# One transformer layer with dilated attention, mLSTM, MLP and gated embedding

A Trainium2 kernel in Tile, and a series of changes to it. Each change is traced through the code, then its result is given.

The kernel keeps activations transposed as [128, 1024] tiles and multiplies float32 values as a high and a low float32r part, in three matmuls through `mm3` or two in `attention`. An attention phase projects queries, keys and values, runs four pairs of attention heads, and stages attention outputs and mLSTM operands in DRAM tiles. A second phase runs the four mLSTM heads two at a time in two passes of `g` and starts the output projection into the `h` tiles. The tail finishes that projection and runs the MLP in eight groups, the gated embedding and the final norm. All semaphores and slots come from the framework, which follows tile reads and writes, so what the author controls is pool sizes, tags and code order.

## The inputs

The reference program's inputs, by name, type and shape:

~~~text
x: float32 [1, 1024, 1024]
p: float32 [1, 1, 1024, 256]
norm_mix_g: float32 [1, 1024]
w_in: float32 [1, 1024, 3592]
conv_w: float32 [1, 4, 1024]
conv_b: float32 [1, 1024]
gate_b: float32 [1, 8]
mlstm_norm_g: float32 [1, 512]
w_out: float32 [1, 1024, 1024]
norm_mlp_g: float32 [1, 1024]
w_up: float32 [1, 1024, 4096]
w_down: float32 [1, 4096, 1024]
norm_ple_g: float32 [1, 1024]
w_ple_gate: float32 [1, 1024, 1024]
w_ple: float32 [1, 256, 1024]
final_norm_g: float32 [1024]
~~~

## The kernel

This version passes the check below.

~~~python
import math
from contextlib import ExitStack
import numpy as np
import concourse.bass as bass
import concourse.tile as tile
from concourse import mybir
from concourse._compat import with_exitstack
F32 = mybir.dt.float32
F32R = mybir.dt.float32r
AF = mybir.ActivationFunctionType
ALU = mybir.AluOpType
PSUM = bass.MemoryType.PSUM
DRAM = bass.MemoryType.DRAM
P = 128
D = 1024
T = 1024
KT = D // P
CH = 512
NCH = T // CH
NB = T // P
AH, AHD = 8, 64
MH, MHD = 4, 128
FF = 4096
PLE = 256
EPS = 1e-6
THETA = 500000.0
PATTERNS = ((128, 1), (512, 4), (2048, 16))
LOW = -1.0e38
C_GMIX, C_GMLP, C_GPLE, C_GFIN = 0, 8, 16, 24
C_CW = 32
C_CB = 64
C_MG = 72
C_GB = 76
NCOL = 80
@with_exitstack
def layer_kernel(ctx, tc, xT, wqk, wv, wgate, wmv, wmqk, wmo, wout, wup, wdown, wpg, wple, pT,
                 cols, cosT, sinT, biasT, identT, maskT, outT):
    nc = tc.nc
    V, S, G, PE = nc.vector, nc.scalar, nc.gpsimd, nc.tensor
    const = ctx.enter_context(tc.tile_pool(name="const", bufs=1))
    act = ctx.enter_context(tc.tile_pool(name="act", bufs=8))
    op = ctx.enter_context(tc.tile_pool(name="op", bufs=16))
    wp = ctx.enter_context(tc.tile_pool(name="wp", bufs=3))
    dram = ctx.enter_context(tc.tile_pool(name="dram", bufs=1, space=DRAM))
    def pair(name, dt=F32R):
        t = act.tile([P, 2, T], dt, name=name, tag="act")
        return t[:, 0], t[:, 1]
    def unit(name, dt=F32R):
        return op.tile([P, T], dt, name=name, tag="op")
    ident = const.tile([P, P], F32, name="ident")
    col = const.tile([P, NCOL], F32, name="col")
    nc.sync.dma_start(col, cols)
    ones = const.tile([P, 1], F32, name="ones")
    V.memset(ones, 1.0)
    mhalf = const.tile([P, NB], F32, name="mhalf")
    V.memset(mhalf, -0.5)
    def load_w(src, name, n=KT * P, eng=V):
        raw = wp.tile([P, KT * P], F32, name=name + "_r", tag="wr", bufs=2)
        nc.sync.dma_start(raw[:, :n], src)
        hi = wp.tile([P, KT * P], F32R, name=name + "_h", tag="wh")
        lo = wp.tile([P, KT * P], F32R, name=name + "_l", tag="wl")
        S.copy(hi[:, :n], raw[:, :n])
        eng.tensor_tensor(lo[:, :n], raw[:, :n], hi.bitcast(F32)[:, :n], op=ALU.subtract)
        return hi, lo
    def split(hl, src, scale=None):
        hi, lo = hl
        if scale is None:
            S.copy(hi, src)
            V.tensor_tensor(lo, src, hi.bitcast(F32), op=ALU.subtract)
        else:
            S.activation(hi, src, AF.Copy, scale=scale)
            V.scalar_tensor_tensor(lo, src, scale, hi.bitcast(F32), op0=ALU.mult, op1=ALU.subtract)
        return hl
    def mm3(ps, wh, wl, xh, xl, start, stop):
        PE.matmul(ps, wh, xh, start=start, stop=False)
        PE.matmul(ps, wh, xl, start=False, stop=False)
        PE.matmul(ps, wl, xh, start=False, stop=stop)
    def proj_chunk(pool, w, acts, evac, name, c, kt_w=P, m=P, off=0):
        wh, wl = w
        n = len(acts)
        ps = pool.tile([P, CH], F32, name=name, tag="mm")
        sl = slice(c * CH, (c + 1) * CH)
        for k in range(n):
            o = off + k * kt_w
            mm3(ps[:m], wh[:, o:o + m], wl[:, o:o + m], acts[k][0][:, sl], acts[k][1][:, sl], k == 0, k == n - 1)
        evac(ps, c, sl)
    def proj(*args, **kw):
        for c in range(NCH):
            proj_chunk(*args, c=c, **kw)
    def col_sum(ps, src, off=0, start=True, stop=True, n=NB):
        for j in range(n):
            PE.matmul(ps[:, off + j:off + j + 1], src[:, j * P:(j + 1) * P], ones, start=start,
                      stop=stop and (start or j == n - 1))
    def bcast_rows(ps, c, n=NB):
        for j in range(n):
            PE.transpose(ps[:, j * P:(j + 1) * P], c[:, j:j + 1].to_broadcast([P, P]), ident)
    def rstd_cols(dst, ssum, tmp):
        V.tensor_scalar(tmp, ssum, 1.0 / D, EPS, op0=ALU.mult, op1=ALU.add)
        G.tensor_tensor(dst, tmp, mhalf, op=ALU.pow)
    mixd = dram.tile([4, P, T], F32, name="mixd")
    qkd = dram.tile([2 * MH, P, T], F32, name="qkd")
    vd = dram.tile([2, P, NB, 256], F32, name="vd")
    sgd = dram.tile([MH, P, T], F32, name="sgd")
    arow = dram.tile([32, T], F32, name="arow")
    mix_scope = ExitStack()
    sm = mix_scope.enter_context(tc.tile_pool(name="sm", bufs=4))
    pmm = mix_scope.enter_context(tc.tile_pool(name="pmm", bufs=3, space=PSUM))
    at_scope = ExitStack()
    mp = at_scope.enter_context(tc.tile_pool(name="mp", bufs=2))
    pss = at_scope.enter_context(tc.tile_pool(name="pss", bufs=1, space=PSUM))
    pst = at_scope.enter_context(tc.tile_pool(name="pst", bufs=2, space=PSUM))
    psa = at_scope.enter_context(tc.tile_pool(name="psa", bufs=1, space=PSUM))
    rstdB = sm.tile([P, T], F32, name="rstdB", bufs=1)
    rcol = sm.tile([P, NB], F32, name="rcol", bufs=1)
    Bcol = sm.tile([P, NB, MH], F32, name="Bcol", bufs=1)
    emm = sm.tile([P, NB, MH], F32, name="emm", bufs=1)
    ghalf = sm.tile([P, MH], F32, name="ghalf", bufs=1)
    def temp(name):
        return mp.tile([P, T], F32, name=name, tag="P", bufs=3)
    def half(name):
        return mp.tile([P, CH + 3], F32, name=name, tag="r2", bufs=4)[:, :CH]
    X = []
    w0 = [load_w(wqk[4 * i], "wqk") for i in range(2)]
    ssum = psa.tile([P, CH], F32, name="ssum", tag="a")
    acc = {}
    for k in range(KT):
        xr = unit("xr", F32)
        nc.sync.dma_start(xr, xT[k])
        X.append(split(pair("x"), xr, col[:, C_GMIX + k:C_GMIX + k + 1]))
        S.activation(xr, xr, AF.Square)
        eng = G if k % 2 else V
        if eng in acc:
            eng.tensor_tensor(acc[eng], acc[eng], xr, op=ALU.add)
        else:
            acc[eng] = xr
    V.tensor_tensor(acc[V], acc[V], acc[G], op=ALU.add)
    col_sum(ssum, acc[V])
    nc.sync.dma_start(ident, identT)
    rtmp = sm.tile([P, NB], F32, name="rtmp", bufs=1)
    rstd_cols(rcol, ssum[:, :NB], rtmp)
    bps = pss.tile([P, T], F32, name="bps", tag="s")
    bcast_rows(bps, rcol)
    S.copy(rstdB, bps)
    S.mul(ghalf, col[:, C_MG:C_MG + MH], 0.5)
    biasS = mp.tile([P, T + P], F32, name="biasS", bufs=1)
    cosS = mp.tile([P, T], F32, name="cosS", bufs=1)
    sinS = mp.tile([P, T], F32, name="sinS", bufs=1)
    nc.sync.dma_start(cosS, cosT)
    nc.sync.dma_start(sinS, sinT)
    nc.sync.dma_start(biasS, biasT)
    V.tensor_tensor(cosS, cosS, rstdB, op=ALU.mult)
    V.tensor_tensor(sinS, sinS, rstdB, op=ALU.mult)
    R = 32
    def gates():
        graw, g1, g2, g3 = [unit("g", F32) for _ in range(4)]
        def ev(ps, c, sl):
            V.tensor_tensor(graw[:2 * R, sl], ps[:2 * R], rstdB[:2 * R, sl], op=ALU.mult)
        proj(pmm, load_w(wgate, "gw", KT * 64, G), X, ev, "g", kt_w=64, m=64)
        gb = col[:, C_GB:C_GB + 1]
        fr, t1, m, A, ir = g1[:R], g2[:R], g2[:R], g3[:R], graw[:R]
        S.activation(fr, graw[R:2 * R], AF.Identity, bias=gb[R:2 * R])
        S.activation(ir, ir, AF.Identity, bias=gb[:R])
        V.scalar_tensor_tensor(t1, fr, -1.0, fr, op0=ALU.mult, op1=ALU.max)
        S.activation(t1, t1, AF.Exp, scale=-1.0)
        S.activation(t1, t1, AF.Ln, bias=1.0)
        V.scalar_tensor_tensor(fr, fr, 0.0, t1, op0=ALU.min, op1=ALU.subtract)
        V.tensor_tensor_scan(m, fr, ir, 0.0, op0=ALU.add, op1=ALU.max)
        V.tensor_tensor(ir, ir, m, op=ALU.subtract)
        V.tensor_tensor(fr[:, 1:], fr[:, 1:], m[:, :T - 1], op=ALU.add)
        V.tensor_tensor(fr, fr, m, op=ALU.subtract)
        mk = temp("mk")[:R]
        nc.sync.dma_start(mk, maskT)
        V.tensor_tensor(fr, fr, mk, op=ALU.mult)
        V.tensor_tensor_scan(A, mk, fr, 0.0, op0=ALU.mult, op1=ALU.add)
        nc.sync.dma_start(arow, A)
        V.tensor_tensor(ir, ir, A, op=ALU.subtract)
        bp = psa.tile([P, CH], F32, name="bp", tag="a")
        for kb in range(NB):
            PE.transpose(bp[:, kb * R:(kb + 1) * R], ir[:, kb * P:(kb + 1) * P], ident[:R, :R])
            PE.transpose(bp[:, 256 + kb * R:256 + (kb + 1) * R], m[:, kb * P:(kb + 1) * P], ident[:R, :R])
        for kb in range(NB):
            S.copy(Bcol[:, kb], bp[:, kb * R + kb:kb * R + R:NB])
        S.activation(emm, bp[:, 256:512].rearrange("p (b h k) -> p b h k", b=NB, h=MH)[:, :, :, 0],
                     AF.Exp, scale=-1.0)
    def values(src, evac, name, eng=G):
        w = [load_w(src[i], name, eng=eng) for i in range(2)]
        for tb in range(NB):
            ps = pmm.tile([P, CH], F32, name=name + "p", tag="mm")
            ts = slice(tb * P, (tb + 1) * P)
            for k in range(KT):
                wh, wl = w[k // 4]
                o = (k % 4) * 256
                mm3(ps[:, :256], X[k][0][:, ts], X[k][1][:, ts], wh[:, o:o + 256], wl[:, o:o + 256],
                    k == 0, k == KT - 1)
            evac(ps, tb)
    def attn_values(hf, eng=G):
        VV = [[unit("vv").rearrange("p (b c) -> p b c", c=256) for _ in range(2)] for _ in range(2)]
        def ev(ps, tb):
            r = rcol[:, tb:tb + 1]
            for i in range(2):
                src = ps[:, i * P:(i + 1) * P].rearrange("p (a c) -> p a c", a=2)
                vv = VV[i][tb // 4][:, tb % 4].rearrange("p (u c) -> p u c", c=64)
                hi, lo = vv[:, 0::3], vv[:, 1:3]
                S.activation(hi, src, AF.Copy, scale=r)
                V.scalar_tensor_tensor(lo, src, r, hi.bitcast(F32), op0=ALU.mult, op1=ALU.subtract)
        values(wv[hf], ev, "av", eng)
        return VV
    def rope(ps, sl):
        q, sh = half("q"), half("sh")
        V.stream_shuffle(sh, ps, [i ^ 8 if i < 16 else i for i in range(32)])
        V.tensor_tensor(q, ps, cosS[:, sl], op=ALU.mult)
        G.tensor_tensor(sh, sh, sinS[:, sl], op=ALU.mult)
        V.tensor_tensor(q, q, sh, op=ALU.add)
        return q
    KSC = -1.0 / math.sqrt(AHD)
    def project_qk(p, w=None):
        QS = [unit("qs") for _ in range(2)]
        KD = [unit("kd") for _ in range(2)]
        KL = unit("kl")
        def ev_q(ps, c, sl):
            q = rope(ps, sl)
            S.copy(QS[0][0:64, sl], q[0:64])
            S.copy(QS[1][64:128, sl], q[64:128])
            V.tensor_tensor(QS[0][64:128, sl], q[0:64], QS[0][0:64, sl].bitcast(F32), op=ALU.subtract)
            V.tensor_tensor(QS[1][0:64, sl], q[64:128], QS[1][64:128, sl].bitcast(F32), op=ALU.subtract)
        def ev_k(ps, c, sl):
            q = rope(ps, sl)
            for a in range(2):
                for b in range(2):
                    S.activation(KD[a][b * 64:(b + 1) * 64, sl], q[a * 64:(a + 1) * 64], AF.Copy, scale=KSC)
            for a in range(2):
                r = slice(a * 64, (a + 1) * 64)
                V.scalar_tensor_tensor(KL[r, sl], q[r], KSC, KD[a][r, sl].bitcast(F32),
                                       op0=ALU.mult, op1=ALU.subtract)
        proj(pmm, w[0] if w else load_w(wqk[p], "wq", eng=G), X, ev_q, "q")
        proj(pmm, w[1] if w else load_w(wqk[4 + p], "wk", eng=G), X, ev_k, "k")
        return QS, KD, KL
    def attention(p, VV, qk):
        QS, KD, KL = qk
        for a in range(2):
            hr = slice(a * 64, (a + 1) * 64)
            lr = slice((1 - a) * 64, (2 - a) * 64)
            for j in range(NB // 2):
                nk = (2 * j + 2) * P
                probs = []
                for i in (2 * j, 2 * j + 1):
                    s = pss.tile([P, T], F32, name="s", tag="s")
                    qs = slice(i * P, (i + 1) * P)
                    for o in range(0, nk, CH):
                        ks = slice(o, min(o + CH, nk))
                        PE.matmul(s[:, ks], QS[a][:, qs], KD[a][:, ks], start=True, stop=False)
                        PE.matmul(s[:, ks], QS[a][hr, qs], KL[hr, ks], start=False, stop=True)
                    pr = temp("pr")
                    mn = sm.tile([P, 1], F32, name="mn")
                    b0 = (NB - 1 - i) * P
                    V.tensor_tensor_reduce(pr[:, :nk], s[:, :nk], biasS[:, b0:b0 + nk], 1.0, -2 * LOW,
                                           op0=ALU.add, op1=ALU.min, accum_out=mn)
                    den = sm.tile([P, 1], F32, name="den")
                    S.activation(pr[:, :nk], pr[:, :nk], AF.Exp, scale=-1.0, bias=mn, accum_out=den)
                    V.reciprocal(den, den)
                    S.activation(pr[:, :nk], pr[:, :nk], AF.Copy, scale=den)
                    probs.append(pr)
                av = psa.tile([P, CH], F32, name="av", tag="a")
                nsb = 2 * j + 2
                for s2 in range(nsb // 2):
                    tp = pst.tile([P, 2, 256], F32, name="tp", tag="t")
                    for u in range(2):
                        sb = slice((2 * s2 + u) * P, (2 * s2 + u + 1) * P)
                        for i in range(2):
                            PE.transpose(tp[:, u, i * P:(i + 1) * P], probs[i][:, sb], ident)
                    ph = mp.tile([P, 2, 256], F32R, name="ph", tag="ph")
                    pl = mp.tile([P, 2, 256], F32R, name="pl", tag="pl")
                    split((ph, pl), tp)
                    for u in range(2):
                        vs = VV[s2 // 2][:, 2 * (s2 % 2) + u, a * P:(a + 1) * P]
                        PE.matmul(av[:, :256], vs, ph[:, u], start=s2 == 0 and u == 0, stop=False)
                        PE.matmul(av[:, :256], vs, pl[:, u], start=False, stop=2 * s2 + u == nsb - 1)
                o = half("o")
                S.copy(o[hr, :256], av[lr, :256])
                V.tensor_tensor(o[hr, :256], o[hr, :256], av[hr, :256], op=ALU.add)
                nc.sync.dma_start(mixd[p, hr, 2 * j * P:(2 * j + 2) * P], o[hr, :256])
    def mvalues(hf, stage):
        st = {}
        def ev(ps, tb):
            if tb % 2 == 0:
                st[0] = stage("v")[:, :CH].rearrange("p (b c) -> p b c", b=2)
            S.activation(st[0][:, tb % 2], ps[:, :256], AF.Copy, scale=rcol[:, tb:tb + 1])
            if tb % 2:
                nc.sync.dma_start(vd[hf, :, tb - 1:tb + 1], st[0])
        values(wmv[hf], ev, "mv")
    def conv_silu(ct, stage):
        w = lambda j: col[:, C_CW + ct * 4 + j:C_CW + ct * 4 + j + 1]
        prev = []
        def ev(ps, c, sl):
            x, y = stage("cx"), stage("cy")[:, :CH]
            V.tensor_tensor(x[:, 3:], ps, rstdB[:, sl], op=ALU.mult)
            if c == 0:
                V.memset(x[:, :3], 0.0)
                prev.append(x)
            else:
                V.tensor_copy(x[:, :3], prev[0][:, CH:])
            V.tensor_scalar(y, x[:, 3:], w(3), col[:, C_CB + ct:C_CB + ct + 1], op0=ALU.mult, op1=ALU.add)
            for j in (2, 1, 0):
                V.scalar_tensor_tensor(y, x[:, j:j + CH], w(j), y, op0=ALU.mult, op1=ALU.add)
            t = stage("ct")[:, :CH]
            S.activation(t, y, AF.Tanh, scale=0.5)
            V.scalar_tensor_tensor(y, t, 1.0, y, op0=ALU.add, op1=ALU.mult)
            nc.sync.dma_start(qkd[ct, :, sl], y)
        proj(pmm, load_w(wmqk[ct], "wm", eng=G), X, ev, "m")
    def out_gate(h, stage):
        def ev(ps, c, sl):
            sg = stage("sg")[:, :CH]
            V.tensor_tensor(sg, ps, rstdB[:, sl], op=ALU.mult)
            S.activation(sg, sg, AF.Tanh, scale=0.5)
            V.tensor_scalar(sg, sg, 1.0, ghalf[:, h:h + 1], op0=ALU.add, op1=ALU.mult)
            nc.sync.dma_start(sgd[h, :, sl], sg)
        proj(pmm, load_w(wmo[h], "wo", eng=G), X, ev, "mo")
    def stage(name):
        return mp.tile([P, CH + 3], F32, name=name, tag="r2", bufs=4)
    qk = project_qk(0, w0)
    gates()
    VV = attn_values(0, V)
    attention(0, VV[0], qk)
    qk = project_qk(1)
    conv_silu(0, stage)
    conv_silu(4, stage)
    attention(1, VV[1], qk)
    qk = project_qk(2)
    VV = attn_values(1)
    conv_silu(1, stage)
    conv_silu(5, stage)
    attention(2, VV[0], qk)
    qk = project_qk(3)
    conv_silu(2, stage)
    conv_silu(6, stage)
    attention(3, VV[1], qk)
    conv_silu(3, stage)
    conv_silu(7, stage)
    at_scope.close()
    psst = mix_scope.enter_context(tc.tile_pool(name="psst", bufs=2, space=PSUM, reuse_waits="tile"))
    psn = mix_scope.enter_context(tc.tile_pool(name="psn", bufs=2, space=PSUM, reuse_waits="tile"))
    psf = mix_scope.enter_context(tc.tile_pool(name="psf", bufs=1, space=PSUM, reuse_waits="tile"))
    cp = mix_scope.enter_context(tc.tile_pool(name="cp", bufs=3, reuse_waits="tile"))
    def half(name, bufs=3):
        return cp.tile([P, CH], F32, name=name, bufs=bufs)
    def stage(name):
        return cp.tile([P, CH], F32, name=name, tag="stage", bufs=2)
    def load_split(src, scale, name, dst):
        r = cp.tile([P, T], F32, name="r", bufs=2)
        nc.sync.dma_start(r, src)
        return split(dst, r, scale)
    def mlstm(h, c, q, k, v, out):
        num = psn.tile([P, CH], F32, name="num", tag="n")
        dsum = half("dsum", 2)
        nkb = (c + 1) * CH // P
        for kb in range(nkb):
            t0 = max(kb * P, c * CH)
            n = (c + 1) * CH - t0
            ts, ks = slice(t0, t0 + n), slice(kb * P, (kb + 1) * P)
            st = psst.tile([P, CH], F32, name="st", tag="st")
            mm3(st[:, :n], k[0][:, ks], k[1][:, ks], q[0][:, ts], q[1][:, ts], True, True)
            w = half("w", 4)
            r = h * NB + kb
            nc.sync.dma_start(w[:, :n], arow[r:r + 1, ts].to_broadcast([P, n]))
            if kb * P >= c * CH:
                G.affine_select(w[:, :P], w[:, :P], pattern=[[1, P]], compare_op=ALU.is_ge,
                                fill=2 * LOW, base=0, channel_multiplier=-1)
            S.activation(w[:, :n], w[:, :n], AF.Exp, bias=Bcol[:, kb, h:h + 1])
            V.tensor_tensor(w[:, :n], w[:, :n], st[:, :n], op=ALU.mult)
            if kb == 0:
                G.tensor_copy(dsum, w)
            else:
                G.tensor_tensor(dsum[:, CH - n:], dsum[:, CH - n:], w[:, :n], op=ALU.add)
            ph = cp.tile([P, CH], F32R, name="mph")
            pl = cp.tile([P, CH], F32R, name="mpl")
            split((ph[:, :n], pl[:, :n]), w[:, :n])
            mm3(num[:, CH - n:], v[0][:, ks], v[1][:, ks], ph[:, :n], pl[:, :n], kb == 0, kb == nkb - 1)
        cl = slice(c * CH, (c + 1) * CH)
        sg = half("sgl")
        nc.sync.dma_start(sg, sgd[h, :, cl])
        sq = stage("sq")
        S.activation(sq, num, AF.Square)
        V.tensor_tensor(sg, sg, num, op=ALU.mult)
        nt = CH // P
        fb = psf.tile([P, CH], F32, name="cs", tag="f")
        col_sum(fb, sq, 0, n=nt)
        col_sum(fb, dsum, nt, n=nt)
        c2 = sm.tile([P, 2 * nt], F32, name="c2", bufs=2)
        V.tensor_copy(c2, fb[:, :2 * nt])
        n2, dn = c2[:, :nt], c2[:, nt:]
        V.scalar_tensor_tensor(dn, dn, -1.0, dn, op0=ALU.mult, op1=ALU.max)
        V.tensor_tensor(dn, dn, emm[:, c * nt:(c + 1) * nt, h], op=ALU.max)
        V.tensor_tensor(dn, dn, dn, op=ALU.mult)
        V.tensor_scalar(n2, n2, 1.0 / MHD, None, op0=ALU.mult)
        V.scalar_tensor_tensor(n2, dn, EPS, n2, op0=ALU.mult, op1=ALU.add)
        V.tensor_scalar(n2, n2, 1e-37, None, op0=ALU.max)
        fcol = sm.tile([P, nt], F32, name="fcol", bufs=2)
        G.tensor_tensor(fcol, n2, mhalf[:, :nt], op=ALU.pow)
        fb = psf.tile([P, CH], F32, name="fb", tag="f")
        bcast_rows(fb, fcol, nt)
        V.tensor_tensor(sg, sg, fb, op=ALU.mult)
        split((out[0][:, cl], out[1][:, cl]), sg)
    def operands(h):
        q = load_split(qkd[h], None, "mq", (unit("mq"), unit("mq")))
        k = load_split(qkd[MH + h], 0.25 / math.sqrt(MHD), "mk", (unit("mk"), unit("mk")))
        vv = (unit("mv"), unit("mv"))
        vr = cp.tile([P, NB, P], F32, name="r", bufs=2)
        nc.sync.dma_start(vr, vd[h // 2, :, :, (h % 2) * P:(h % 2 + 1) * P])
        split(vv, vr.rearrange("p b c -> p (b c)"))
        return q, k, vv
    def add_to(k):
        def ev(ps, c, sl):
            V.tensor_tensor(h[k][:, sl], h[k][:, sl], ps, op=ALU.add)
        return ev
    def out_first(k):
        t = unit("h", F32)
        nc.sync.dma_start(t, xT[k])
        h.append(t)
        proj(pmm, load_w(wout[0, k], "wo", KT // 2 * P), mixa, add_to(k), "o")
    h = []
    mvalues(0, stage)
    out_gate(0, stage)
    out_gate(1, stage)
    mixm = [pair("mixm") for _ in range(MH)]
    mixa = []
    for g in range(2):
        ops = [operands(2 * g + i) for i in range(2)]
        for c in range(NCH):
            for i in range(2):
                mlstm(2 * g + i, c, *ops[i], mixm[2 * g + i])
        if g == 0:
            mvalues(1, stage)
            out_gate(2, stage)
            out_gate(3, stage)
            mixa += [load_split(mixd[p], None, "mixa", pair("mixa")) for p in range(4)]
        for k in range(4):
            out_first(4 * g + k)
    mix_scope.close()
    with ExitStack() as tail:
        tl = tail.enter_context(tc.tile_pool(name="tl", bufs=2, reuse_waits="tile"))
        hid = tail.enter_context(tc.tile_pool(name="hid", bufs=4, reuse_waits="tile"))
        pmm = tail.enter_context(tc.tile_pool(name="pmm2", bufs=6, space=PSUM, reuse_waits="tile"))
        psx = tail.enter_context(tc.tile_pool(name="psx", bufs=1, space=PSUM, reuse_waits="tile"))
        rB = tl.tile([P, T], F32, name="rB", bufs=1)
        def ztile(name):
            return tl.tile([P, T], F32, name=name, tag="z")
        def normed(name, k):
            if k < 4:
                t = hid.tile([P, 2, T], F32R, name=name, tag="hid")
                return t[:, 0], t[:, 1]
            return unit(name), unit(name)
        def ssq(state, src):
            sq = ztile("sq") if state is not None else pair("state", F32)[0]
            S.activation(sq, src, AF.Square)
            if state is None:
                return sq
            V.tensor_tensor(state, state, sq, op=ALU.add)
            return state
        def rstd_rows(state):
            cs = psx.tile([P, T], F32, name="cs2", tag="x")
            col_sum(cs, state)
            a = tl.tile([P, NB], F32, name="ra", tag="ra")
            b = tl.tile([P, NB], F32, name="rb", tag="rb")
            rstd_cols(b, cs[:, :NB], a)
            bp = psx.tile([P, T], F32, name="bp2", tag="x")
            bcast_rows(bp, b)
            S.copy(rB, bp)
        def finish(k, state, gcol):
            state = ssq(state, h[k])
            return state, split(normed("hg", k), h[k], col[:, gcol + k:gcol + k + 1])
        state, hg = None, []
        for k in range(KT):
            proj(pmm, load_w(wout[1, k], "wo", KT // 2 * P), mixm, add_to(k), "o")
            state, o = finish(k, state, C_GMLP)
            hg.append(o)
        rstd_rows(state)
        GR = 4
        NG = FF // P // GR
        state, hp = None, []
        for g in range(NG):
            hidden = []
            for f in range(GR):
                z = ztile("z")
                def ev(ps, c, sl):
                    V.scalar_tensor_tensor(z[:, sl], ps, 0.0, rB[:, sl], op0=ALU.max, op1=ALU.mult)
                proj(pmm, load_w(wup[g * GR + f], "wu"), hg, ev, "u")
                S.activation(z, z, AF.Square)
                hidden.append(split(pair("hidden"), z))
            for k2 in range(KT // 2):
                w = load_w(wdown[g, k2], "wd")
                for i in range(2):
                    k = 2 * k2 + i
                    proj(pmm, w, hidden, add_to(k), "d", off=i * GR * P)
                    if g == NG - 1:
                        state, o = finish(k, state, C_GPLE)
                        hp.append(o)
        rstd_rows(state)
        pp = []
        for k in range(PLE // P):
            pr = ztile("pr2")
            nc.sync.dma_start(pr, pT[k])
            pp.append(split(pair("pp"), pr))
        wpl = []
        for k in range(2):
            pr = ztile("wr2")
            nc.sync.dma_start(pr, wple[k])
            wpl.append(split(pair("wpl"), pr))
        gate = {}
        def ev_gate(k):
            def ev(ps, c, sl):
                ga = ztile("ga")[:, :CH]
                V.tensor_tensor(ga, ps, rB[:, sl], op=ALU.mult)
                S.activation(ga, ga, AF.Tanh, scale=0.5)
                gate[k, c] = ga
            return ev
        def ev_emb(k):
            def ev(ps, c, sl):
                ga = gate[k, c]
                V.scalar_tensor_tensor(ga, ga, 1.0, ps, op0=ALU.add, op1=ALU.mult)
                V.scalar_tensor_tensor(h[k][:, sl], ga, 0.5, h[k][:, sl], op0=ALU.mult, op1=ALU.add)
            return ev
        fin = {}
        def embed(w, k, c):
            sl = slice(c * CH, (c + 1) * CH)
            proj_chunk(pmm, w, hp, ev_gate(k), "pg", c)
            proj_chunk(pmm, wpl[k // 4], pp, ev_emb(k), "pl", c, off=(k % 4) * 2 * P)
            if k == 0:
                if c == 0:
                    fin[0], fin[1] = [t[:, :CH] for t in pair("fin", F32)]
                S.activation(fin[c], h[k][:, sl], AF.Square)
            else:
                sq = ztile("sq3")[:, :CH]
                S.activation(sq, h[k][:, sl], AF.Square)
                V.tensor_tensor(fin[c], fin[c], sq, op=ALU.add)
        def final(c):
            nt = CH // P
            sl = slice(c * CH, (c + 1) * CH)
            cs = psx.tile([P, T], F32, name="cs3", tag="x")
            col_sum(cs, fin[c], n=nt)
            a = tl.tile([P, nt], F32, name="ra3", tag="ra")
            b = tl.tile([P, nt], F32, name="rb3", tag="rb")
            V.tensor_scalar(a, cs[:, :nt], 1.0 / D, EPS, op0=ALU.mult, op1=ALU.add)
            G.tensor_tensor(b, a, mhalf[:, :nt], op=ALU.pow)
            bp = psx.tile([P, T], F32, name="bp3", tag="x")
            bcast_rows(bp, b, nt)
            for k in range(KT):
                if k % 4 == 0:
                    o4 = act.tile([P, 4, CH], F32, name="out", tag="act")
                o = o4[:, k % 4]
                V.scalar_tensor_tensor(o, h[k][:, sl], col[:, C_GFIN + k:C_GFIN + k + 1], bp[:, :CH],
                                       op0=ALU.mult, op1=ALU.mult)
                nc.sync.dma_start(outT[k, :, sl], o)
        LATE = 3
        for k in range(KT - LATE):
            w = load_w(wpg[k], "wpg")
            for c in range(NCH):
                embed(w, k, c)
        ws = [load_w(wpg[k], "wpg") for k in range(KT - LATE, KT)]
        for c in range(NCH):
            for i in range(LATE):
                embed(ws[i], KT - LATE + i, c)
            final(c)
def _tables():
    half = AHD // 4 // 2
    inv = np.power(np.float32(THETA), -np.arange(half, dtype=np.float32) / np.float32(half))
    ang = (np.arange(T, dtype=np.float32)[:, None] * inv[None]).astype(np.float32)
    c, s = np.cos(ang).T, np.sin(ang).T
    cosT = np.ones((P, T), np.float32)
    sinT = np.zeros((P, T), np.float32)
    for a in (0, 64):
        cosT[a:a + half], cosT[a + half:a + 2 * half] = c, c
        sinT[a:a + half], sinT[a + half:a + 2 * half] = -s, s
    dist = np.arange(P)[:, None] + (NB - 1) * P - np.arange(T + P)[None]
    mult = np.zeros(dist.shape)
    for w, d in PATTERNS:
        mult += (dist >= 0) & (dist % d == 0) & (dist // d <= w // d)
    bias = np.full(dist.shape, LOW, np.float32)
    bias[mult > 0] = np.log(mult[mult > 0])
    bias = -bias
    mask = (np.arange(T)[None] >= (np.arange(32) % NB)[:, None] * P).astype(np.float32)
    return cosT, sinT, bias.astype(np.float32), np.eye(P, dtype=np.float32), mask
def kernel(**inputs):
    import concourse.bacc as _bacc
    from concourse.bass_utils import run_bass_kernel_spmd as _run
    a = {n: np.asarray(v) for n, v in inputs.items()}
    def tiles(w):
        k, n = w.shape
        return w.reshape(k // P, P, n // P, P).transpose(2, 1, 0, 3).reshape(n // P, P, k)
    def vtiles(w):
        return w.reshape(2, 4, P, 2, 256).transpose(3, 0, 2, 1, 4).reshape(2, 2, P, T)
    def vec(v):
        return v.reshape(-1, P).T
    w_in = a["w_in"][0]
    cols = np.zeros((P, NCOL), np.float32)
    cols[:, C_GMIX:C_GMIX + 8] = vec(a["norm_mix_g"][0])
    cols[:, C_GMLP:C_GMLP + 8] = vec(a["norm_mlp_g"][0])
    cols[:, C_GPLE:C_GPLE + 8] = vec(a["norm_ple_g"][0])
    cols[:, C_GFIN:C_GFIN + 8] = vec(a["final_norm_g"])
    for j in range(4):
        cols[:, C_CW + j:C_CW + 32:4] = vec(a["conv_w"][0, j])
    cols[:, C_CB:C_CB + 8] = vec(a["conv_b"][0])
    cols[:, C_MG:C_MG + 4] = vec(a["mlstm_norm_g"][0])
    cols[:64, C_GB] = np.repeat(a["gate_b"][0], 8)
    wg = np.repeat(w_in[:, 3584:], 8, axis=1).reshape(KT, P, 64).transpose(1, 0, 2).reshape(P, KT * 64)
    wd = a["w_down"][0].reshape(8, 4, P, 4, 2, P).transpose(0, 3, 2, 4, 1, 5).reshape(8, 4, P, 1024)
    wpl = a["w_ple"][0].reshape(2, P, 2, 4, P).transpose(2, 1, 3, 0, 4).reshape(2, P, 1024)
    cosT, sinT, bias, ident, mask = _tables()
    arrays = {
        "xT": a["x"][0].T.reshape(KT, P, T), "wqk": tiles(w_in[:, :1024]), "wv": vtiles(w_in[:, 1024:1536]),
        "wgate": wg, "wmv": vtiles(w_in[:, 2560:3072]), "wmqk": tiles(w_in[:, 1536:2560]),
        "wmo": tiles(w_in[:, 3072:3584]), "wout": np.stack([tiles(a["w_out"][0][i * 512:(i + 1) * 512]) for i in range(2)]), "wup": tiles(a["w_up"][0]),
        "wdown": wd, "wpg": tiles(a["w_ple_gate"][0]), "wple": wpl,
        "pT": a["p"][0, 0].T.reshape(2, P, T), "cols": cols, "cosT": cosT, "sinT": sinT, "biasT": bias,
        "identT": ident, "maskT": mask,
    }
    arrays = {n: np.ascontiguousarray(v) for n, v in arrays.items()}
    nc = _bacc.Bacc("TRN2", target_bir_lowering=False, num_devices=1)
    args = [nc.dram_tensor(n, v.shape, mybir.dt.from_np(v.dtype), kind="ExternalInput").ap()
            for n, v in arrays.items()]
    args.append(nc.dram_tensor("outT", (KT, P, T), F32, kind="ExternalOutput").ap())
    with tile.TileContext(nc) as tc:
        layer_kernel(tc, *args)
    r = _run(nc, [arrays], core_ids=[0])
    out = np.asarray(r.results[0]["outT"]).reshape(D, T)
    return np.ascontiguousarray(out.T).reshape(1, T, D)
~~~

## The check

Each version is built for the chip and then run in the instruction-level simulator with its race detector on. The run must end, and the outputs must be finite and agree with the reference within bounds. A version can fail by a data race (a PSUM bank conflict among them), a semaphore race, a deadlock, NaN or inf, wrong values, a read of memory that it has not written, or a refusal by the build. The simulator fills memory that was never written with NaN and refuses most reads of bytes that still belong to an earlier tile. Tile gives a tile its slot at its first write; tiles of one tag take their slots in the order in which the code first writes them, while other ready work may be reordered; a deadlock over slots is found when the kernel is built.

## Change 1, to the kernel above

~~~diff
--- before.py
+++ after.py
@@ -316,7 +316,7 @@
             nc.sync.dma_start(sgd[h, :, sl], sg)
         proj(pmm, load_w(wmo[h], "wo", eng=G), X, ev, "mo")
     def stage(name):
-        return mp.tile([P, CH + 3], F32, name=name, tag="r2", bufs=4)
+        return mp.tile([P, CH + 3], F32, name=name, tag="stage", bufs=3)
     qk = project_qk(0, w0)
     gates()
     VV = attn_values(0, V)
~~~

The attention-phase `stage` now takes its tiles from a tag of its own, "stage", with three slots, instead of sharing the four "r2" slots with `half`. Two things are to be checked: whether `conv_silu` can hold the first chunk's `cx` until `prev[0][:, CH:]` is read with three slots, and whether `mp` with the added tag fits in SBUF beside the other open pools.

For the first chunk `conv_silu` takes `cx`, `cy` and `ct`, which fill three slots. The second `cx` is written before `V.tensor_copy(x[:, :3], prev[0][:, CH:])` reads the first, so it needs a slot while the first `cx` is held. The first `ct` is last read by `V.scalar_tensor_tensor(y, t, 1.0, y, ...)` and the first `cy` by its store to `qkd`. Neither depends on the second chunk, so both slots come back for the second `cx` and `cy`. The second `ct` takes the first `cx`'s slot after that copy, and three slots suffice.

`half` still owns "r2": four slots of 515 floats, 2060 bytes padded to 2080, or 8.1 KiB. With "P" at 12, `biasS` 4.5, `cosS` and `sinS` 8, `ph` and `pl` 8, `mp` needs 40.6 KiB. Three more slots of 2080 bytes bring it to 46.7.

The page "SBUF — State Buffer" of the Trainium skill leaves 224 − 16 = 208 KiB per partition. `act` takes 64, `op` 64, `wp` 32, `sm` 4.7 and `const` 0.9, in all 165.6. Less than 42.5 KiB remains, so `mp` cannot be placed.

Verdict: the build refuses it.

Result: the version was refused by the build.

~~~text
ValueError: Not enough space for pool "mp" with 46.71875 kb per partition, max_allocated=0 in MemoryType.SB. There was 42.25 kb per partition left
  Pool allocated at kernel.py:109
  line 622, in kernel: layer_kernel(tc, *args)
~~~

## Change 2, to the kernel above

~~~diff
--- before.py
+++ after.py
@@ -39,7 +39,7 @@
     V, S, G, PE = nc.vector, nc.scalar, nc.gpsimd, nc.tensor
     const = ctx.enter_context(tc.tile_pool(name="const", bufs=1))
     act = ctx.enter_context(tc.tile_pool(name="act", bufs=8))
-    op = ctx.enter_context(tc.tile_pool(name="op", bufs=16))
+    op = ctx.enter_context(tc.tile_pool(name="op", bufs=14))
     wp = ctx.enter_context(tc.tile_pool(name="wp", bufs=3))
     dram = ctx.enter_context(tc.tile_pool(name="dram", bufs=1, space=DRAM))
     def pair(name, dt=F32R):
~~~

The `op` pool shrinks from sixteen slots to fourteen, with every user of `unit` left as it was. Two things are to be checked: whether the `h` tiles and the `operands` tiles of the second `g` pass find slots together, and whether the eight `h` tiles and the `normed` tiles for `k` of four and above find slots together in the tail.

Each `out_first` tile `unit("h", F32)` stays live into the tail, and the first pass makes four. The second pass calls `operands` twice before any `mlstm`, six `unit` tiles each. That is 4 + 12 = 16 tiles for fourteen slots: everything up to head 3's two `mk` tiles is placed, and its first `mv` waits.

Only head 2's tiles can free a slot, and their last reads are in `mlstm(2, 1)`. Before it in code order stands `mlstm(3, 0)`, which splits four key blocks into `mph` tiles. Three fill that tag's slots and are freed only by `mm3(num[:, CH - n:], v[0][:, ks], ...)`, which reads the missing `mv`. The fourth `mph` waits, and behind it every `mph` of `mlstm(2, 1)`. The four `w` slots fill too, so the last reads of `q` and `k` are not reached. Head 2 releases nothing and the circle closes.

The tail holds a second fault: eight `h` tiles and four `normed` pairs also make sixteen. It lies behind the second pass, so the first is met first.

Verdict: it deadlocks.

Result: the version deadlocked.

~~~text
DeadlockException: Deadlock detected!
Tile mv_5517 (needed by I-5521, InstTensorCopy from kernel.py::68) is waiting for a slot of tag 'op' of pool 'op' (bufs=14); all of that tag's slots are held by h_5343, h_5379, h_5415, h_5451, mk_5493, mk_5494, mk_5511, mk_5512, mq_5487, mq_5488, mq_5505, mq_5506, mv_5499, mv_5500.
Tile mph_5704 (needed by I-5706, InstTensorCopy from kernel.py::68) is waiting for a slot of tag 'mph' (without tag= or offset=, a tile's tag is its name) of pool 'cp' (bufs=3); all of that tag's slots are held by mph_5647, mph_5666, mph_5685.
Tile w_5797 (needed by I-5798, InstDMACopy from kernel.py::364) is waiting for a slot of tag 'w' (without tag= or offset=, a tile's tag is its name) of pool 'cp' (bufs=4); all of that tag's slots are held by w_5696, w_5749, w_5765, w_5781.
[cut]
~~~

## Change 3, to the kernel above

~~~diff
--- before.py
+++ after.py
@@ -103,10 +103,10 @@
     sgd = dram.tile([MH, P, T], F32, name="sgd")
     arow = dram.tile([32, T], F32, name="arow")
     mix_scope = ExitStack()
+    mp = mix_scope.enter_context(tc.tile_pool(name="mp", bufs=2))
     sm = mix_scope.enter_context(tc.tile_pool(name="sm", bufs=4))
     pmm = mix_scope.enter_context(tc.tile_pool(name="pmm", bufs=3, space=PSUM))
     at_scope = ExitStack()
-    mp = at_scope.enter_context(tc.tile_pool(name="mp", bufs=2))
     pss = at_scope.enter_context(tc.tile_pool(name="pss", bufs=1, space=PSUM))
     pst = at_scope.enter_context(tc.tile_pool(name="pst", bufs=2, space=PSUM))
     psa = at_scope.enter_context(tc.tile_pool(name="psa", bufs=1, space=PSUM))
~~~

The `mp` pool is opened first in `mix_scope` rather than in `at_scope`, so it stays open until `mix_scope.close()`. Two things are to be checked: whether the pools are still opened and closed in a properly nested order, and whether `mp` and `cp`, open at the same time, fit in SBUF with the other pools.

`mix_scope` now enters `mp`, `sm` and `pmm`, and `at_scope` enters `pss`, `pst` and `psa`. `at_scope.close()` removes the last three, which were opened last. `mix_scope` then adds `psst`, `psn`, `psf` and `cp`, and its own close removes everything in reverse, ending with `mp`. The nesting is proper.

`mp` holds "P" 12 KiB, "r2" 8.1 (four slots of 2080 bytes), `biasS` 4.5, `cosS` and `sinS` 8, `ph` and `pl` 8: 40.6 KiB. `at_scope.close()` no longer returns them, since that scope now holds only PSUM pools.

`cp` needs `w` 4 × 2 KiB, `dsum` 2 × 2, `sgl` 3 × 2, "stage" 2 × 2, `r` 2 × 4, `mph` 3 × 2 and `mpl` 3 × 2, which is 42 KiB. Open beside it are `act` 64, `op` 64, `wp` 32, `sm` 4.7, `const` 0.9 and `mp` 40.6, in all 206.2 of the 208 KiB usable per partition. Less than 2 KiB is left for a pool of 42, so the build cannot place `cp`.

Verdict: the build refuses it.

Result: the version was refused by the build.

~~~text
ValueError: Not enough space for pool "cp" with 42 kb per partition, max_allocated=0 in MemoryType.SB. There was 1.625 kb per partition left
  Pool allocated at kernel.py:343
  line 622, in kernel: layer_kernel(tc, *args)
~~~

## Change 4, to the kernel above

~~~diff
--- before.py
+++ after.py
@@ -39,7 +39,7 @@
     V, S, G, PE = nc.vector, nc.scalar, nc.gpsimd, nc.tensor
     const = ctx.enter_context(tc.tile_pool(name="const", bufs=1))
     act = ctx.enter_context(tc.tile_pool(name="act", bufs=8))
-    op = ctx.enter_context(tc.tile_pool(name="op", bufs=16))
+    op = ctx.enter_context(tc.tile_pool(name="op", bufs=14))
     wp = ctx.enter_context(tc.tile_pool(name="wp", bufs=3))
     dram = ctx.enter_context(tc.tile_pool(name="dram", bufs=1, space=DRAM))
     def pair(name, dt=F32R):
@@ -117,8 +117,6 @@
     ghalf = sm.tile([P, MH], F32, name="ghalf", bufs=1)
     def temp(name):
         return mp.tile([P, T], F32, name=name, tag="P", bufs=3)
-    def half(name):
-        return mp.tile([P, CH + 3], F32, name=name, tag="r2", bufs=4)[:, :CH]
     X = []
     w0 = [load_w(wqk[4 * i], "wqk") for i in range(2)]
     ssum = psa.tile([P, CH], F32, name="ssum", tag="a")
@@ -206,7 +204,8 @@
         values(wv[hf], ev, "av", eng)
         return VV
     def rope(ps, sl):
-        q, sh = half("q"), half("sh")
+        q = mp.tile([P, CH], F32, name="q")
+        sh = mp.tile([P, CH], F32, name="sh")
         V.stream_shuffle(sh, ps, [i ^ 8 if i < 16 else i for i in range(32)])
         V.tensor_tensor(q, ps, cosS[:, sl], op=ALU.mult)
         G.tensor_tensor(sh, sh, sinS[:, sl], op=ALU.mult)
@@ -275,7 +274,7 @@
                         vs = VV[s2 // 2][:, 2 * (s2 % 2) + u, a * P:(a + 1) * P]
                         PE.matmul(av[:, :256], vs, ph[:, u], start=s2 == 0 and u == 0, stop=False)
                         PE.matmul(av[:, :256], vs, pl[:, u], start=False, stop=2 * s2 + u == nsb - 1)
-                o = half("o")
+                o = mp.tile([P, 256], F32, name="o")
                 S.copy(o[hr, :256], av[lr, :256])
                 V.tensor_tensor(o[hr, :256], o[hr, :256], av[hr, :256], op=ALU.add)
                 nc.sync.dma_start(mixd[p, hr, 2 * j * P:(2 * j + 2) * P], o[hr, :256])
@@ -302,7 +301,7 @@
             V.tensor_scalar(y, x[:, 3:], w(3), col[:, C_CB + ct:C_CB + ct + 1], op0=ALU.mult, op1=ALU.add)
             for j in (2, 1, 0):
                 V.scalar_tensor_tensor(y, x[:, j:j + CH], w(j), y, op0=ALU.mult, op1=ALU.add)
-            t = stage("ct")[:, :CH]
+            t = x[:, :CH]
             S.activation(t, y, AF.Tanh, scale=0.5)
             V.scalar_tensor_tensor(y, t, 1.0, y, op0=ALU.add, op1=ALU.mult)
             nc.sync.dma_start(qkd[ct, :, sl], y)
@@ -316,7 +315,7 @@
             nc.sync.dma_start(sgd[h, :, sl], sg)
         proj(pmm, load_w(wmo[h], "wo", eng=G), X, ev, "mo")
     def stage(name):
-        return mp.tile([P, CH + 3], F32, name=name, tag="r2", bufs=4)
+        return mp.tile([P, CH + 3], F32, name=name, tag="stage", bufs=3)
     qk = project_qk(0, w0)
     gates()
     VV = attn_values(0, V)
@@ -433,8 +432,8 @@
             out_gate(2, stage)
             out_gate(3, stage)
             mixa += [load_split(mixd[p], None, "mixa", pair("mixa")) for p in range(4)]
-        for k in range(4):
-            out_first(4 * g + k)
+        for k in ((0, 1), (2, 3, 4, 5, 6, 7))[g]:
+            out_first(k)
     mix_scope.close()
     with ExitStack() as tail:
         tl = tail.enter_context(tc.tile_pool(name="tl", bufs=2, reuse_waits="tile"))
@@ -445,6 +444,8 @@
         def ztile(name):
             return tl.tile([P, T], F32, name=name, tag="z")
         def normed(name, k):
+            if k == KT - 1:
+                return pair(name)
             if k < 4:
                 t = hid.tile([P, 2, T], F32R, name=name, tag="hid")
                 return t[:, 0], t[:, 1]
~~~

The change cuts `op` to fourteen slots, splits "r2" into separate tags, puts the tanh result of `conv_silu` in `x`, defers `out_first` calls and moves the last `normed` pair to `act`. Two things are to be checked: whether `prev[0][:, CH:]` still holds the convolution input when the second chunk copies it, and whether the simultaneously live `unit` tiles never exceed fourteen.

The first chunk writes its 512 inputs to `x[:, 3:]`, columns 3 to 514. `t = x[:, :CH]` covers columns 0 to 511, and the tanh writes it after every tap has read `x`, an order kept by the tracked dependences. `prev[0][:, CH:]` is columns 512 to 514, inputs 509 to 511, which the tanh does not touch. Two chunks now take four "stage" tiles; the second `cy` gets the first `cy`'s slot after its store, so three slots serve.

In attention, five `project_qk` tiles stand beside at most four from `gates` or `attn_values`: nine. The second pass holds two `h` and twelve `operands` tiles, exactly fourteen. The six later `h` tiles are first written after those and wait only for `mlstm` calls that need no `h`.

In the tail, eight `h` tiles and two each for `k` of 4, 5 and 6 make fourteen. The last pair goes to `act`, where four `mixm` and `state` leave room among eight. In code order the later needs of `act` stay within eight too: `hg[7]` and four `hidden`; then four `hidden`, `state` and `hp[7]`; then `hp[7]`, two `pp`, two `wpl`, `fin` and two `out` tiles. The `hp` units come after the last reads of `hg`. `mp` needs 48.6 KiB, and shrinking `op` leaves over 50.

Verdict: it passes the check.

Result: the version passed the check.

## Change 5, on top of change 4

~~~diff
--- before.py
+++ after.py
@@ -315,7 +315,7 @@
             nc.sync.dma_start(sgd[h, :, sl], sg)
         proj(pmm, load_w(wmo[h], "wo", eng=G), X, ev, "mo")
     def stage(name):
-        return mp.tile([P, CH + 3], F32, name=name, tag="stage", bufs=3)
+        return mp.tile([P, CH + 3], F32, name=name, tag="r2", bufs=4)
     qk = project_qk(0, w0)
     gates()
     VV = attn_values(0, V)
~~~

The attention-phase `stage` returns to the tag "r2" with four slots, in place of the tag "stage" with three. Two things are to be checked: whether "r2" serves only `stage` tiles, so that no other user competes for its slots, and whether `mp` with the fourth slot still fits in SBUF beside the other open pools.

In the version it starts from, the attention-phase `half` is gone: `q`, `sh` and `o` take `mp.tile` without a tag, so each has its own name as tag. Only `stage` then uses "r2", for `cx` and `cy` of `conv_silu`. The two chunks take four tiles, one per slot, so no other user competes and no wait is circular.

The pool's size is a sum over tags. "P" is 3 × 4 KiB = 12, `biasS` 4.5, `cosS` and `sinS` 8, `ph` and `pl` 8. `q` and `sh` have the pool's two slots of 2 KiB each, 8, and `o` two of 1 KiB, 2. That is 42.5 KiB. An "r2" slot of 515 floats is 2060 bytes, padded to 2080; four are 8.125 KiB, so `mp` needs 50.625.

Open beside it are `act` 64, `op` 14 × 4 = 56, `wp` 32, `sm` 4.72 and `const` 0.88, in all 157.6 KiB. Of 224 − 16 = 208 KiB per partition that leaves about 50.4. `mp` is over by a few hundred bytes and is refused.

Verdict: the build refuses it.

Result: the version was refused by the build.

~~~text
ValueError: Not enough space for pool "mp" with 50.625 kb per partition, max_allocated=0 in MemoryType.SB. There was 50.25 kb per partition left
  Pool allocated at kernel.py:109
  line 623, in kernel: layer_kernel(tc, *args)
~~~

## Change 6, on top of change 4

~~~diff
--- before.py
+++ after.py
@@ -432,8 +432,8 @@
             out_gate(2, stage)
             out_gate(3, stage)
             mixa += [load_split(mixd[p], None, "mixa", pair("mixa")) for p in range(4)]
-        for k in ((0, 1), (2, 3, 4, 5, 6, 7))[g]:
-            out_first(k)
+        for k in range(4):
+            out_first(4 * g + k)
     mix_scope.close()
     with ExitStack() as tail:
         tl = tail.enter_context(tc.tile_pool(name="tl", bufs=2, reuse_waits="tile"))
~~~

The `out_first` calls go back to four after each `g` pass, instead of two after the first and six after the second. Two things are to be checked: whether `h[k]` is the tile that `out_first(k)` appended when `add_to(k)` uses it, and whether the fourteen `op` slots hold the `h` tiles made so far together with the second pass's `operands` tiles.

`out_first` runs `h.append(t)` before its `proj`, and `ev` looks up `h[k]` when the evacuation is traced. The calls go through 0 to 3 and then 4 to 7, so list position equals `k` and `h[k]` is the tile just made. The first place holds.

Four `h` tiles, live into the tail, now exist before the second pass. `operands(2)` and `operands(3)` want six `unit` tiles each before the first `mlstm`. Of sixteen, fourteen fit: four `h`, six of head 2, and `mq` and `mk` of head 3. Head 3's first `mv` waits for a fifteenth slot.

The `h` tiles free nothing there, and head 2's tiles are last read in `mlstm(2, 1)`. The earlier `mlstm(3, 0)` has four key blocks but `mph` three slots. The three `mph` tiles in them wait for the `num` matmuls that read `v`, the missing `mv`. The fourth `mph` cannot be written, nor can any later one of `mlstm(2, 1)`. Each block that waits for an `mph` keeps its `w`, so the four `w` slots fill and the last reads of `q` and `k` are not reached either. Head 2 therefore keeps its six slots, `mv` keeps waiting, and the circle is closed.

Verdict: it deadlocks.

Result: the version deadlocked.

~~~text
DeadlockException: Deadlock detected!
Tile mv_5501 (needed by I-5505, InstTensorCopy from kernel.py::68) is waiting for a slot of tag 'op' of pool 'op' (bufs=14); all of that tag's slots are held by h_5327, h_5363, h_5399, h_5435, mk_5477, mk_5478, mk_5495, mk_5496, mq_5471, mq_5472, mq_5489, mq_5490, mv_5483, mv_5484.
Tile mph_5688 (needed by I-5690, InstTensorCopy from kernel.py::68) is waiting for a slot of tag 'mph' (without tag= or offset=, a tile's tag is its name) of pool 'cp' (bufs=3); all of that tag's slots are held by mph_5631, mph_5650, mph_5669.
Tile w_5781 (needed by I-5782, InstDMACopy from kernel.py::363) is waiting for a slot of tag 'w' (without tag= or offset=, a tile's tag is its name) of pool 'cp' (bufs=4); all of that tag's slots are held by w_5680, w_5733, w_5749, w_5765.
[cut]
~~~

## Change 7, on top of change 4

~~~diff
--- before.py
+++ after.py
@@ -444,8 +444,6 @@
         def ztile(name):
             return tl.tile([P, T], F32, name=name, tag="z")
         def normed(name, k):
-            if k == KT - 1:
-                return pair(name)
             if k < 4:
                 t = hid.tile([P, 2, T], F32R, name=name, tag="hid")
                 return t[:, 0], t[:, 1]
~~~

The last `normed` result no longer comes from `pair` in `act`, but from two `unit` tiles like the other results with `k` of four and above. Two things are to be checked: whether the fourteen `op` slots hold all `h` tiles and these `normed` tiles at once, and whether the `hg` tiles are released before the `hp` tiles need their slots.

`normed` now gives `hid` tiles for `k` below four and two `unit` tiles for each of `k` 4, 5, 6 and 7. By then all eight `h` tiles exist and stay live, since the down projections and `final` still use them. Eight plus eight is sixteen for fourteen `op` slots: the pairs for 4, 5 and 6 fill them, and the first tile of `hg[7]` waits.

A slot must come from an `hg` pair. Each is read by every up projection, because `proj_chunk` loops over all eight `acts`, in groups up to the last of eight. The first up projection cannot pass its `k` of 7 without `hg[7]`, so no pair is released. The `h` tiles wait behind it too, as their next adds need `hidden`. Three `wup` loads fill the three "wh" slots, their matmuls stuck on the same operand, and the fourth waits.

The `hp` tiles are first written in the last group, after its up projections, so code order does put the last reads of `hg` before them. That point is never reached, because `hg[7]` is never written.

Verdict: it deadlocks.

Result: the version deadlocked.

~~~text
DeadlockException: Deadlock detected!
Tile wu_h_6776 (needed by I-6778, InstTensorCopy from kernel.py::62) is waiting for a slot of tag 'wh' of pool 'wp' (bufs=3); all of that tag's slots are held by wu_h_6587, wu_h_6650, wu_h_6713.
Tile hg_6557 (needed by I-6559, InstActivation from kernel.py::71) is waiting for a slot of tag 'op' of pool 'op' (bufs=14); all of that tag's slots are held by h_5327, h_5363, h_6003, h_6039, h_6075, h_6111, h_6147, h_6183, hg_6434, hg_6435, hg_6475, hg_6476, hg_6516, hg_6517.
Tile wd_r_6898 (needed by I-6899, InstDMACopy from kernel.py::59) is waiting for a slot of tag 'wr' of pool 'wp' (bufs=2); all of that tag's slots are held by wd_r_6836, wu_r_6774.
If the tiles on a line above must be live at the same time, raise bufs= for their tag or give some of them another tag.
[cut]
~~~
